# A change to a kernel

A Trainium2 kernel in raw Bass. Each change is traced through the code before it is run; then its result is given, and at the end why.

## The inputs

From the reference program:

~~~python
D_MODEL = 2048
BATCH = 1
SEQ = 256
DEPTH = 2
N_MEM = 256
HEAD_DIM = 128
N_MEM_HEADS = 4
MEM_W = N_MEM_HEADS * HEAD_DIM
MIX_W = D_MODEL - MEM_W
DN_HEADS = MIX_W // HEAD_DIM
DN_CHUNK = 64
CONV_W = 5
GM_GROUPS = MIX_W // HEAD_DIM
GM_CHUNK = 128
FFN_HIDDEN = 4 * D_MODEL
N_MIXERS = 2
N_DN_LAYERS = (DEPTH + 1) // 2
N_GM_LAYERS = DEPTH // 2
DN_IN = 4 * MIX_W + 4 * DN_HEADS + MEM_W
GM_IN = 2 * MIX_W + MEM_W
RMS_EPS = 1e-6
L2_EPS = 1e-6
kernel_name = "bidir_hybrid_deltanet_gmlp_memxattn"
_drawn_inputs = setup_inputs
def setup_inputs(seed: int = 0) -> dict:
    key = jax.random.key(seed)
    ks = jax.random.split(key, 24)
    f32 = jnp.float32
    nrm = lambda k, shape, scale: jax.random.normal(k, shape, f32) * scale
    gain = lambda k, shape: 1.0 + 0.05 * jax.random.normal(k, shape, f32)
    dt = jnp.exp(jax.random.uniform(ks[5], (N_DN_LAYERS, 2, DN_HEADS), f32)
                 * (np.log(0.1) - np.log(0.001)) + np.log(0.001))
    return {
        "x": nrm(ks[0], (BATCH, SEQ, D_MODEL), 1.0),
        "mem": nrm(ks[1], (BATCH, N_MEM, D_MODEL), 1.0),
        "mem_norm_g": gain(ks[2], (D_MODEL,)),
        "tok_norm_g": gain(ks[3], (DEPTH, D_MODEL)),
        "dn_w_in": nrm(ks[4], (N_DN_LAYERS, D_MODEL, DN_IN), D_MODEL ** -0.5),
        "dn_conv_w": nrm(ks[6], (N_DN_LAYERS, CONV_W, 3 * MIX_W), CONV_W ** -0.5),
        "dn_a_log": jnp.log(jax.random.uniform(ks[7], (N_DN_LAYERS, 2, DN_HEADS), f32, 1.0, 16.0)),
        "dn_dt_bias": dt + jnp.log(-jnp.expm1(-dt)),
        "dn_out_norm_g": gain(ks[8], (N_DN_LAYERS, HEAD_DIM)),
        "gm_w_in": nrm(ks[9], (N_GM_LAYERS, D_MODEL, GM_IN), D_MODEL ** -0.5),
        "gm_v_norm_g": gain(ks[10], (N_GM_LAYERS, MIX_W)),
        "gm_w_s": nrm(ks[11], (N_GM_LAYERS, GM_GROUPS, GM_CHUNK, GM_CHUNK), 0.5 * GM_CHUNK ** -0.5),
        "gm_b_s": gain(ks[12], (N_GM_LAYERS, GM_GROUPS, GM_CHUNK)),
        "mem_w_kv": nrm(ks[13], (DEPTH, D_MODEL, 2 * MEM_W), D_MODEL ** -0.5),
        "tok_w_out": nrm(ks[14], (DEPTH, MIX_W + MEM_W, D_MODEL), (MIX_W + MEM_W) ** -0.5),
        "ffn_norm_g": gain(ks[15], (DEPTH, D_MODEL)),
        "ffn_w1": nrm(ks[16], (DEPTH, D_MODEL, FFN_HIDDEN), D_MODEL ** -0.5),
        "ffn_w2": nrm(ks[17], (DEPTH, FFN_HIDDEN, D_MODEL), FFN_HIDDEN ** -0.5),
        "final_norm_g": gain(ks[18], (D_MODEL,)),
    }
def setup_inputs(seed=0):
    import zlib
    import numpy as np
    out = dict(_drawn_inputs(seed))
    spreads = {}
    factors = {'mem_norm_g': 8.0, 'gm_v_norm_g': 21.964, 'gm_b_s': 11.13, 'dn_out_norm_g': 3.748}
    for name, (base, spread) in spreads.items():
        noise = np.random.default_rng([zlib.crc32(name.encode()), seed]).standard_normal(out[name].shape)
        drawn = base * np.exp(spread * noise) if base else spread * noise
        out[name] = __import__('jax').numpy.asarray(drawn.astype(out[name].dtype))
    for name, factor in factors.items():
        out[name] = (out[name] * factor).astype(out[name].dtype)
    return out
~~~

## The kernel

This version passes the check below. Parts that the changes do not touch are left out, as marked.

~~~python
from contextlib import ExitStack
from itertools import chain
import numpy as np
import concourse.bass as bass
from concourse import mybir
F32 = mybir.dt.float32
F32R = mybir.dt.float32r
ACT = mybir.ActivationFunctionType
ALU = mybir.AluOpType
AX = mybir.AxisListType
P = 128
D = 2048
SEQ = 256
HD = 128
NH = 12
MIX = NH * HD
CONV = 5
HID = 8192
NB = 512
KT = D // P
SLABS = 8
STAGE = 22528
SLOTS = 8
EPS = 1e-6
LEVELS = (2, 4, 8, 16, 32, 64)
# ... lines 26 to 32 stand in the diff
    i = np.arange(P)
    upper = i[:, None] <= i[None, :]
    c = np.zeros((P, C_ALL), np.float32)
    c[:, C_ID:C_ID + P] = np.eye(P)
    c[:, C_UP:C_UP + P] = upper
    c[:, C_LO:C_LO + P] = upper.T
    c[:, C_BIGF:C_BIGF + P] = np.where(upper, 0.0, BIG)
    c[:, C_BIGB:C_BIGB + P] = np.where(upper.T, 0.0, BIG)
    first = (i[:, None] % 2 == 1) & (i[None, :] == i[:, None] - 1)
    c[:, C_M1L:C_M1L + P] = -first.astype(np.float32)
    c[:, C_M1T:C_M1T + P] = -first.T.astype(np.float32)
    c[:, C_ONE:C_ONE + P] = 1.0
    j = np.arange(HALF)
# ... lines 46 to 51 stand in the diff
R_FFN = (25, 60)
R_GM = 49
B_QM, B_DN, B_GM = 4, 5, 53
B_OUT = (17, 60)
B_FFN = (21, 64)
# ... lines 57 to 66 stand in the diff
A_DN2 = A_MIX0 + 4
A_MIX0B = A_DN2 + DN_AUX
A_FN0 = A_MIX0B + 2
A_FFN0 = A_FN0 + 8
A_TN1 = A_FFN0 + 32
A_WS = A_TN1 + 8
A_SG = A_WS + 3
A_ATT1 = A_SG + 6
A_MIX1 = A_ATT1 + 12
A_FN1 = A_MIX1 + 6
A_FFN1 = A_FN1 + 8
A_FFN = (A_FFN0, A_FFN1)
assert DN_AUX % 4 == 0
# ... lines 80 to 86 stand in the diff
N_SMALL = 93
def level_aux(l, direction, what):
    return DI + 6 * l + 2 * (l > 1) + {"Y": 0, "XT": 2, "XY": 4}[what] + direction
def encoder_trunk(nc, x, mem, consts, mem_norm_g, tok_norm_g, dn_w_in, dn_conv_w, dn_a_log, dn_dt_bias,
                  dn_out_norm_g, gm_w_in, gm_v_norm_g, gm_w_s, gm_b_s, mem_w_kv, tok_w_out, ffn_norm_g,
                  ffn_w1, ffn_w2, final_norm_g, out):
    ctx = ExitStack()
    sem_of = {}
    def sem(name):
        if name not in sem_of:
            sem_of[name] = ctx.enter_context(nc.semaphore(name))
        return sem_of[name]
    def sb(stack, name, shape, dt=F32):
        return stack.enter_context(nc.sbuf_tensor(name, shape, dt))
    with ctx:
        cst = sb(ctx, "cst", [P, C_ALL])
        dn = ExitStack()
        r1 = sb(dn, "r1", [P, 6192])
        tok = sb(dn, "tok", [P, 3, 2, NB])
        kqT = sb(dn, "kqT", [P, 2, 4, SEQ])
        Y = sb(dn, "Y", [P, 2, 8, P])
        attnT = sb(dn, "attnT", [P, 2, 2, 4, P])
        state_out = sb(dn, "state_out", [P, 2, 2, NB])
        pairY = sb(dn, "pairY", [P, 2, 4, P])
        gall = sb(dn, "gall", [P, 2 * G_ROWS, NH])
# ... lines 112 to 117 stand in the diff
        rs = sb(dn, "rs", [P, 3, 2, 4])
        before = ExitStack()
        wg_both = sb(before, "wg_both", [P, KT, 96], F32R)
        wg_hi, wg_lo = wg_both[:, :, 0:48], wg_both[:, :, 48:96]
        gate_T = sb(before, "gate_T", [P, SEQ])
        before.close()
        projections = sb(dn, "projections", [P, 3 * 2 * NB + 16])
        dn.close()
# ... lines 126 to 140 left out
        stage = sb(ctx, "stage", [P, STAGE])
        w_hi = sb(ctx, "w_hi", [P, SLOTS, NB], F32R)
# ... lines 143 to 162 left out
        zeros = sb(ctx, "zeros", [P, HALF])
        banks = [ctx.enter_context(nc.psum_tensor(f"pair{i}", [P, NB], F32)) for i in range(4)]
        aux = [ctx.enter_context(nc.psum_tensor(f"aux{i}", [P, NB], F32)) for i in range(4)]
# ... lines 166 to 168 left out
        ktok = Y[:].rearrange("p d (m h) i -> p d m (h i)", m=2)
# ... lines 170 to 176 left out
        NT = r1[:, 0:2048].rearrange("p (d m h i) -> p d m h i", d=2, m=2, h=4)
        XL = r1[:, 2048:4096].rearrange("p (d m h i) -> p d m h i", d=2, m=2, h=4)
        XoddT = r1[:, 4096:5120].rearrange("p (d c i) -> p d c i", d=2, c=4)
        XT0 = r1[:, 5120:6144].rearrange("p (m h i) -> p m h i", m=2, h=4)
        Xodd = r1[:, 5120:6144].rearrange("p (d x j) -> p d x j", d=2, x=8)
        Wmat = [XT0, XL[:, 1]]
# ... lines 183 to 190 stand in the diff
        kdec = [by_head(tok[:, 1, d]) for d in range(2)]
        v_tok = [by_head(tok[:, 2, m]) for m in range(2)]
        mem_tok = r1[:, 0:4096].rearrange("p (m d) -> p m d", m=2)
        junk_early = [attnT[:].rearrange("p a b h i -> p (a b h i)"), state_out[:].rearrange("p a b n -> p (a b n)")]
        early = dict(q=r1[:, 4096:5120].rearrange("p (m c) -> p m c", m=2),
                     qT=r1[:, 5120:6144].rearrange("p (h t) -> p h t", h=4),
# ... lines 197 to 202 left out
        ident = cst[:, C_ID:C_ID + P]
        ones = cst[:, C_ONE:C_ONE + P]
# ... lines 205 to 219 left out
        def drained(e, n, rounds=0):
            e.wait_ge(aux_drained[n % 4], rounds + (n // 4 + 2))
# ... lines 222 to 250 left out
        def _(sp):
# ... lines 252 to 277 left out
            sp.dma_start(cst[:, 0:P], consts[:, 0:P]).then_inc(sem("identity_loaded"), 16)
# ... lines 279 to 287 left out
            for half in range(2):
                cols = slice(half * (D // 2), (half + 1) * (D // 2))
# ... lines 290 to 301 left out
            sp.dma_start(cst[:, P:], consts[:, P:]).then_inc(sem("consts_loaded"), 16)
# ... lines 303 to 323 left out
            sp.dma_start(vgain[:], gm_v_norm_g[0:1].broadcast_to([P, MIX])).then_inc(sem("vgain_loaded"), 16)
# ... lines 325 to 329 left out
            sp.dma_start(final_gain, final_norm_g.rearrange("(a d) -> a d", a=1)
                         .broadcast_to([P, D])).then_inc(sem("final_gain_loaded"), 16)
# ... lines 332 to 339 left out
        def _(pe):
# ... lines 341 to 356 left out
            def proj_block(B, R, parity, fill=None, between=None):
                for s in range(SLABS):
                    if fill is not None:
                        drained(pe, fill[s])
# ... lines 361 to 363 left out
            def transposes(n, pieces, rounds=0):
                may_fill(pe, n, rounds)
                for col, src in pieces:
                    w = src.shape[0]
                    t = pe.transpose(aux[n % 4][0:src.shape[1], col:col + w], src, cst[0:w, C_ID:C_ID + w])
                t.then_inc(aux_filled[n % 4], 1)
# ... lines 370 to 372 left out
            def block_steps(B, R, fill=None):
                for s in range(SLABS):
                    if fill is not None:
                        drained(pe, fill[s])
# ... lines 377 to 412 left out
            def gates():
# ... lines 414 to 420 left out
                drained(pe, n)
# ... lines 422 to 426 left out
                pe.wait_ge(sem("consts_loaded"), 16)
                pe.wait_ge(sem("gate_steps"), 9)
                b = aux[n % 4]
                for m in range(2):
                    row = 2 * (G_G + m)
                    for d, c in ((0, C_UP), (1, C_LO)):
                        pe.matmul(b[:, m * 24 + d * 12:m * 24 + d * 12 + 12], cst[:, c:c + P],
                                  gall[:, row + d, :], start=True, stop=True)
                    mm = pe.matmul(b[:, 48 + m * 24:72 + m * 24], ones, gall[:, row:row + 2, :], start=True, stop=True)
                mm.then_inc(aux_filled[n % 4], 1)
                yield
            def attention(layer, n0, R):
# ... lines 439 to 444 left out
                for m in range(2):
                    for hp in range(2):
                        n = n0 + 2 + 2 * m + hp
                        drained(pe, n0 + hp)
# ... lines 449 to 460 left out
                for hp in range(2):
                    n = n0 + 10 + hp
                    drained(pe, n0 + 6 + 2 * hp)
                    drained(pe, n0 + 7 + 2 * hp)
# ... lines 465 to 472 left out
            def deltanet(g, base, rnd):
                bank = lambda n: aux[(base + n) % 4]
                fill = lambda n: may_fill(pe, base + n, rnd)
                have = lambda n: drained(pe, base + n, rnd)
                done = lambda mm, n: mm.then_inc(aux_filled[(base + n) % 4], 1)
                def product(n, lhs, rhs, width, mats, part=slice(0, P)):
                    fill(n)
                    for i in range(mats):
                        mm = pe.matmul(bank(n)[part, i * width:(i + 1) * width], lhs(i), rhs(i), start=True, stop=True)
                    done(mm, n)
                def by_tokens(X, n0):
                    pe.wait_ge(sem("silu_done"), g * 3 + (X + 1))
                    for m in range(2):
                        transposes(base + n0 + m,
                                   [(k * P, conv[X][:, k, m * P:(m + 1) * P]) for k in range(4)], rnd)
                for X in range(3):
                    for m in range(2):
                        pe.wait_ge(result_drained[m], g * 4 + (R_DN + X + 4))
# ... lines 491 to 496 stand in the diff
                yield
                by_tokens(1, DD + 2)
                yield
                yield
                for X in range(2):
                    for m in range(2):
                        have(DD + 2 * X + m)
                    for hp in range(2):
                        pair_transposes(base + DE + 2 * X + hp, tok[:, X], hp, rnd)
# ... lines 506 to 513 stand in the diff
                    have(DE + n)
                for m in range(2):
                    for hp in range(2):
                        n = DG + 2 * m + hp
                        fill(n)
                        for k in range(2):
                            hh = 2 * hp + k
                            mm = pe.matmul(bank(n)[:, k * 256:(k + 1) * 256], kqT[:, 1, hh, m * P:(m + 1) * P],
                                           kqT[:, 0:2, hh, m * P:(m + 1) * P], start=True, stop=True)
                        done(mm, n)
                yield
                yield
                for d in range(2):
                    for m in range(2):
# ... lines 528 to 533 stand in the diff
                    even = lambda c, d: XL[:, d, c // 2, 2 * (c % 2):2 * (c % 2) + 2, :].rearrange(
                        "p h (b two s) -> p h b two s", two=2, s=s)[:, :, :, 0, :]
                    for d in range(2):
                        pe.wait_ge(sem("odd_rows_ready"), g * 2 * len(LEVELS) + (2 * l + d + 1))
                        if l == 0:
                            if d == 0:
# ... lines 540 to 542 left out
                        else:
                            have(level_aux(l - 1, d, "XY"))
                        product(level_aux(l, d, "Y"), lambda c: two_of(NTodd, d, c), lambda c: even(c, d), P, 4)
                    for d in range(2):
                        pe.wait_ge(sem("odd_columns_ready"), g * 2 * len(LEVELS) + (2 * l + d + 1))
                        transposes(base + level_aux(l, d, "XT"),
                                   [(c * P, two_of(Xodd, d, c)) for c in range(4)], rnd)
                    yield
                    for d in range(2):
                        have(level_aux(l, d, "Y"))
                        have(level_aux(l, d, "XT"))
                        product(level_aux(l, d, "XY"), lambda c: XoddT[:, d, c, :], lambda c: pairY[:, d, c, :], P, 4)
                    if l == 1:
# ... lines 556 to 571 stand in the diff
                                lambda i: v_tok[d][:, 2 * hp + i, :], P, 2)
                yield
                for d in range(2):
                    have(DWV + 2 * d)
                    have(DWV + 2 * d + 1)
# ... lines 577 to 581 left out
                for X, n in ((1, DKS), (0, DQS)):
                    for d in range(2):
                        if X == 1:
                            have(DST + d)
                        product(n + d, lambda i: kqT[:, X, i, (1 - d) * P:(2 - d) * P], lambda i: S[:, d, i, :], P, 4)
                yield
                for d in range(2):
                    have(DKS + d)
                    product(DWR + d, lambda i: Wmat[d][:, 1 - d, i, :], lambda i: v_tok[1 - d][:, i, :], P, 4)
                yield
                for d in range(2):
                    have(DWR + d)
# ... lines 594 to 606 left out
            def projection_part(part, t, R):
                for n in range(4):
                    for j, p in enumerate(part):
                        if p < 6:
                            drained(pe, mix_fill[0][p])
                        else:
                            pe.wait_ge(sem("attention_split"), 1)
                        slab(t // 8, t % 8, R + n, (R + n) % 2, 2 * p, xT_hi, xT_lo, j == 0, j == len(part) - 1)
# ... lines 615 to 619 left out
            beside(deltanet(2, A_DN2, 0), projection_part(PART_A, 8 * B_OUT[0], R_OUT[0]), ALONE)
# ... lines 621 to 630 left out
            def ffn(layer, next_steps, next_fill=None):
                for half in range(2):
# ... lines 633 to 642 left out
                    def down(i, c, between):
                        for s in range(16):
                            if s == 4 and between is not None:
                                between()
                            drained(pe, A_FFN[layer] + s, half * 4)
# ... lines 648 to 659 left out
            def mixing():
# ... lines 661 to 665 left out
                for q in range(3):
                    drained(pe, A_WS + q)
# ... lines 668 to 685 left out
            def out_block(n):
                for s in range(SLABS):
                    if s < 6:
                        drained(pe, mix_fill[1][s])
# ... lines 690 to 705 left out
        def _(act):
            def split(B, s):
                for kt in (2 * s, 2 * s + 1):
                    slot = kt % SLOTS
                    act.wait_ge(landed[slot], B * 32 + 16 * (kt // SLOTS + 1))
                    act.activation(w_hi[:, slot], raw[:, slot], ACT.Copy).then_inc(hi_ready, 1)
# ... lines 712 to 733 left out
            def operand_hi(n, p, gain):
                filled(act, n)
                if gain is None:
                    act.activation(xT_hi[:, 2 * p:2 * p + 2, :], pair(n), ACT.Copy).then_inc(sem("xT_hi_ready"), 2)
# ... lines 738 to 757 left out
            drained(act, A_SMALL)
# ... lines 759 to 777 left out
            act.activation(wg_hi[:], wg, ACT.Copy).then_inc(sem("gate_hi"), 1)
# ... lines 779 to 827 left out
            def deltanet(g, base, rnd):
                fil = lambda n: filled(act, base + n, rnd)
                bank = lambda n: aux[(base + n) % 4]
                halves = lambda n: bank(n)[:].rearrange("p (k t) -> p k t", k=2)
                free = lambda ins, n: freed(ins, base + n)
# ... lines 833 to 835 left out
                def squares(X):
                    for m in range(2):
                        n = DD + 2 * X + m
                        fil(n)
                        act.activation(sq[:, 2 * X + m], bank(n)[:].rearrange("p (h i) -> p h i", h=4), ACT.Square
                                       ).then_inc(sem("head_squares"), 1)
                for X in range(3):
                    if X == 2:
                        fil(DA + 5)
                    for n in (2 * X, 2 * X + 1):
                        fil(DA + n)
                        c = 2 * (n % 2)
                        for k in range(2):
                            w = conv_w[:, bass.ds(g * 4 + (CONV // 2 * 36 + X * 12 + c + k), 1)]
                            act.activation(conv[X][:, c + k], halves(DA + n)[:, k], ACT.Copy, scale=w
                                           ).then_inc(sem("centre_tap"), 1)
                        free(act.activation(xpad[X][:, c:c + 2, 2:2 + SEQ], halves(DA + n), ACT.Copy), DA + n)
# ... lines 853 to 863 left out
                for X in range(2):
                    for hp in range(2):
                        n = DE + 2 * X + hp
                        fil(n)
                        free(act.activation(kqT[:, X, 2 * hp:2 * hp + 2, :], halves(n), ACT.Copy), n)
                yield
                for f in range(4):
                    drained(act, base + DF + f, rnd)
                    act.activation(NT[:, f // 2, f % 2], NT[:, f // 2, f % 2], ACT.Exp).then_inc(sem("decay_ready"), 1)
# ... lines 873 to 875 left out
                def odd_rows(s):
                    for d in range(2):
                        act.activation(NTodd[:, d].rearrange("p x (b s) -> p x b s", s=s),
                                       NT[:, d].rearrange("p m h (b two s) -> p (m h) b two s", two=2, s=s)[:, :, :, 1, :],
                                       ACT.Copy).then_inc(sem("odd_rows_ready"), 1)
                for m in range(2):
                    n = DH + 2 + m
# ... lines 883 to 893 stand in the diff
                        if l > 0:
                            drained(act, base + level_aux(l - 1, d, "XY"), rnd)
                        elif d == 0:
                            act.wait_ge(sem("x0_vector"), g * 2 + 2)
                        else:
                            act.wait_ge(sem("x0_pool"), g * 4 + 4)
                        act.activation(Xodd[:, d].rearrange("p x (b s) -> p x b s", s=s),
                                       XL[:, d].rearrange("p m h (b two s) -> p (m h) b two s", two=2, s=s)[:, :, :, 1, :],
                                       ACT.Copy).then_inc(sem("odd_columns_ready"), 1)
                    for d in range(2):
                        n = level_aux(l, d, "XT")
                        fil(n)
                        free(act.activation(XoddT[:, d].rearrange("p c i -> p (c i)"), bank(n)[:], ACT.Copy), n)
                    if l + 1 < len(LEVELS):
                        odd_rows(LEVELS[l + 1])
                    if l == 1:
                        silu(2)
                    yield
                    if l == 1:
                        for m in range(2):
# ... lines 914 to 925 stand in the diff
                    fil(DST + d)
                    free(act.activation(S[:, d], by_head(bank(DST + d)[:]), ACT.Copy), DST + d)
                yield
                yield
                yield
                for d in range(2):
                    drained(act, base + DO2 + d, rnd)
                for m in range(2):
                    act.activation(sq[:, m], by_head(o[:, m]), ACT.Square).then_inc(sem("out_squares"), 1)
# ... lines 935 to 960 left out
            act.activation(xT_hi[:, 12:16, :], moT[0], ACT.Copy).then_inc(sem("xT_hi_ready"), 4)
            beside(deltanet(2, A_DN2, 0), out_part(8 * B_OUT[0], 24), ALONE)
# ... lines 963 to 969 left out
            def hidden(layer, half, it, j):
                for q in range(2):
                    n = A_FFN[layer] + 2 * j + q
                    filled(act, n, half * 4 + it)
                    act.activation(hid_hi[:, bass.ds(it * 8 + (4 * j + 2 * q), 2), :], pair(n), ACT.Copy
# ... lines 975 to 1037 left out
            def out_split():
# ... lines 1039 to 1043 left out
                act.activation(xT_hi[:, 12:16, :], moT[1], ACT.Copy).then_inc(sem("xT_hi_ready"), 4)
# ... lines 1045 to 1060 left out
            for half in range(2):
                t = xn_late[:, 0, half * (D // 2):(half + 1) * (D // 2)]
                act.activation(t, t, ACT.Copy, scale=rstd[:, 0, 0:1]).then_inc(sem("output_ready0"), 1)
        @block.vector
        def _(dve):
# ... lines 1066 to 1094 left out
            def sum_squares(src, junk, m, k=0):
                dve.tensor_tensor_reduce(out=junk, in0=src, in1=src, scale=1.0, scalar=0.0, op0=ALU.mult,
                                         op1=ALU.add, accum_out=stat[:, k, m:m + 1]).then_inc(sem(f"squares_summed{m}"), 1)
# ... lines 1098 to 1113 left out
            def over(v, n):
                return v.unsqueeze(1).broadcast_to([P, n, v.shape[1]])
# ... lines 1116 to 1124 left out
            drained(dve, A_SMALL)
# ... lines 1126 to 1140 left out
            dve.tensor_tensor(wg_lo[:], wg, wg_hi[:].bitcast(F32), ALU.subtract).then_inc(sem("gate_weights_split"), 1)
# ... lines 1142 to 1147 left out
            def gates():
# ... lines 1149 to 1153 left out
                freed(dve.tensor_tensor(gate_T[0:96, :], gate_T[0:96, :], aux[n % 4][0:96, SEQ:], ALU.add), n)
# ... lines 1155 to 1158 left out
                for m in range(2):
                    dve.tensor_scalar(gt[:, m], aux[n % 4][:, m * 96:m * 96 + 48], rstd[:, 0, m:m + 1], None, ALU.mult
                                      ).then_inc(sem("gate_scaled"), 1)
                dve.wait_ge(sem("gate_scaled"), 2)
                for m in range(2):
                    e = dve.scalar_tensor_tensor(out=gt[:, m], in0=aux[n % 4][:, m * 96 + 48:m * 96 + 96],
                                                 scalar=rstd[:, 0, m:m + 1], in1=gt[:, m], op0=ALU.mult, op1=ALU.add)
# ... lines 1166 to 1168 left out
                drained(dve, n)
                dve.wait_ge(sem("gate_rows_loaded"), 32)
                dve.tensor_tensor(gtmp[:, 0], gt[:, :, 0:24], over(rows24[:, 1], 2), ALU.add).then_inc(steps, 1)
                dve.wait_ge(steps, 1)
                dve.tensor_scalar(gtmp[:, 1], gtmp[:, 0], -1.0, None, ALU.mult).then_inc(steps, 1)
# ... lines 1174 to 1179 left out
                dve.tensor_tensor(gtmp[:, 0], gtmp[:, 0], gtmp[:, 4], ALU.add).then_inc(steps, 1)
                dve.wait_ge(steps, 5)
                dve.tensor_tensor(gtmp[:, 0], gtmp[:, 0], over(rows24[:, 0], 2), ALU.mult).then_inc(steps, 1)
                dve.wait_ge(steps, 6)
                gm = lambda a: gall[:, 2 * a:2 * a + 4, :].rearrange("p (m d) h -> p m (d h)", m=2)
                dve.tensor_scalar(gm(G_G), gtmp[:, 0], -1.0, None, ALU.mult).then_inc(steps, 1)
                dve.tensor_scalar(gtmp[:, 3], gtmp[:, 3], 1.0, None, ALU.add).then_inc(steps, 1)
# ... lines 1187 to 1192 left out
                drained(dve, n)
                dve.tensor_copy(gm(G_GC), gx[:, 0:48].rearrange("p (m c) -> p m c", m=2)).then_inc(steps, 1)
                dve.tensor_tensor(gtmp[:, 0].rearrange("p m c -> p (m c)"), gx[:, 48:96], gx[:, 0:48], ALU.subtract
# ... lines 1196 to 1198 left out
                dve.tensor_scalar(gm(G_NEG), gm(G_EGC), -1.0, None, ALU.mult).then_inc(steps, 1)
                yield
            def attention(layer, n0):
                prob = buffers[layer]["prob"]
                yield
                for j in range(4):
# ... lines 1205 to 1209 left out
                    dve.tensor_scalar(nmax[:, 2 * j:2 * j + 2], amax[:, 2 * j:2 * j + 2], -(HD ** -0.5), None, ALU.mult
# ... lines 1211 to 1213 left out
                for j in range(4):
                    drained(dve, n0 + 2 + j)
                dve.reciprocal(arec[:], asum[:]).then_inc(sem("sum_inverse"), 1)
                dve.wait_ge(sem("sum_inverse"), layer + 1)
                for j in range(4):
                    t = prob[:, j // 2, 2 * (j % 2):2 * (j % 2) + 2, :]
                    dve.tensor_tensor(t, t, arec[:, 2 * j:2 * j + 2].unsqueeze(2).broadcast_to([P, 2, SEQ]), ALU.mult
# ... lines 1221 to 1225 left out
            def deltanet(g, base, rnd):
                fil = lambda n: filled(dve, base + n, rnd)
                have = lambda n: drained(dve, base + n, rnd)
                bank = lambda n: aux[(base + n) % 4]
                heads = lambda n: by_head(bank(n)[:])
                free = lambda ins, n: freed(ins, base + n)
                beta = lambda m, d, hh: gs[:, 2 * (G_BETA + m) + d, hh:hh + 1]
                taps = sem("conv_tap")
                def convolve(X, *steps):
                    for i in steps:
                        tap = (0, 1, 3, 4)[i]
                        if i == 0:
                            have(DA + 2 * X)
                            have(DA + 2 * X + 1)
                        for c in range(4):
                            w = conv_w[:, bass.ds(g * 4 + (tap * 36 + X * 12 + c), 1)]
                            if i > 0:
                                dve.wait_ge(taps, g * 48 + (16 * X + 4 * (i - 1) + c + 1))
                            dve.scalar_tensor_tensor(out=conv[X][:, c], in0=xpad[X][:, c, tap:tap + SEQ], scalar=w,
                                                     in1=conv[X][:, c], op0=ALU.mult, op1=ALU.add).then_inc(taps, 1)
                def square_sums(X):
                    for m in range(2):
                        dve.wait_ge(sem("head_squares"), g * 4 + (2 * X + m + 1))
                        dve.tensor_reduce(ss[:, X, m], sq[:, 2 * X + m], AX.X, ALU.add).then_inc(sem("head_sums"), 1)
                    f = float(HD) if X == 0 else 1.0
                    dve.wait_ge(sem("head_sums"), g * 6 + (3 * X + 2))
                    dve.tensor_scalar(ss[:, X], ss[:, X], f, f * EPS, ALU.mult, ALU.add).then_inc(sem("head_sums"), 1)
                def normalise(X):
                    for m in range(2):
# ... lines 1255 to 1260 stand in the diff
                convolve(0, 2, 3)
                yield
                convolve(1, 0, 1)
                yield
# ... lines 1265 to 1276 stand in the diff
                yield
                convolve(2, 1)
# ... lines 1279 to 1286 stand in the diff
                for m in range(2):
                    for hp in range(2):
                        n = DG + 2 * m + hp
                        fil(n)
                        view = bank(n)[:].rearrange("p (k two i) -> p k two i", k=2, two=2)
                        for d in range(2):
                            dve.tensor_tensor(attnT[:, d, m, 2 * hp:2 * hp + 2, :], view[:, :, 0, :],
                                              NT[:, d, m, 2 * hp:2 * hp + 2, :], ALU.mult).then_inc(sem("attn_ready"), 1)
                        dve.wait_ge(sem("attn_ready"), g * 8 + (2 * (2 * m + hp) + 2))
                        for d in range(2):
                            for k in range(2):
                                hh = 2 * hp + k
                                e = dve.scalar_tensor_tensor(out=NT[:, d, m, hh, :], in0=view[:, k, 1, :],
                                                             scalar=beta(m, d, hh), in1=NT[:, d, m, hh, :],
                                                             op0=ALU.mult, op1=ALU.mult)
                                if (d, k) != (1, 1):
                                    e.then_inc(sem("n_part"), 1)
                        free(e, n)
                yield
                yield
                for m in range(2):
                    n = DH + m
                    fil(n)
# ... lines 1310 to 1315 stand in the diff
                    for d in range(2):
                        n = level_aux(l, d, "Y")
                        fil(n)
                        for side in range(2):
                            part = slice(side * HALF, (side + 1) * HALF)
                            e = dve.tensor_tensor(pairY[part, d, :, part], heads(n)[part, :, part],
                                                  mask[part].unsqueeze(1).broadcast_to([HALF, 4, HALF]), ALU.mult)
                            if side == 0:
                                e.then_inc(sem("y_half"), 1)
                        free(e, n)
                    if l == 0:
                        convolve(2, 2)
                    yield
                    for d in range(2):
                        n = level_aux(l, d, "XY")
                        fil(n)
                        t = XL[:, d].rearrange("p m h (b two s) -> p (m h) b two s", two=2, s=s)[:, :, :, 0, :]
                        free(dve.tensor_tensor(t, t, bank(n)[:].rearrange("p (x b s) -> p x b s", x=8, s=s),
                                               ALU.subtract), n)
                    if l == 0:
                        convolve(2, 3)
                    yield
                yield
                def new_values(d, m, n, heads_of=slice(0, 4)):
                    fil(n)
                    k = heads_of.stop - heads_of.start
                    b = gs[:, 2 * (G_BETA + m) + d, heads_of].unsqueeze(2).broadcast_to([P, k, P])
                    free(dve.tensor_tensor(v_new[d][:, heads_of], heads(n)[:, 0:k], b, ALU.mult), n)
                for d in range(2):
                    for hp in range(2):
                        new_values(d, d, DWV + 2 * d + hp, slice(2 * hp, 2 * hp + 2))
                yield
                for d in range(2):
                    fil(DO1 + d)
                    free(dve.tensor_copy(o[:, d], bank(DO1 + d)[:]), DO1 + d)
                yield
                for n, kind in ((DKS, G_NEG), (DQS, G_EGC)):
                    for d in range(2):
                        m = 1 - d
                        fil(n + d)
                        if n == DQS:
                            have(DO1 + m)
                        dst = v_tok[m] if n == DKS else by_head(o[:, m])
                        for i in range(4):
                            e = dve.scalar_tensor_tensor(out=dst[:, i], in0=heads(n + d)[:, i],
                                                         scalar=gs[:, 2 * (kind + m) + d, i:i + 1],
                                                         in1=dst[:, i], op0=ALU.mult, op1=ALU.add)
                            if i < 3:
                                e.then_inc(sem("head_part"), 1)
                        free(e, n + d)
# ... lines 1366 to 1369 left out
                for d in range(2):
                    m = 1 - d
                    fil(DO2 + d)
                    have(DQS + d)
                    free(dve.tensor_tensor(o[:, m], o[:, m], bank(DO2 + d)[:], ALU.add), DO2 + d)
                for m in range(2):
                    dve.wait_ge(sem("out_squares"), g * 2 + (m + 1))
                    dve.tensor_reduce(ss[:, 2, m], sq[:, m], AX.X, ALU.add).then_inc(sem("out_sums"), 1)
                dve.wait_ge(sem("out_sums"), g * 3 + 2)
                dve.tensor_scalar(ss[:, 2], ss[:, 2], 1.0 / HD, EPS, ALU.mult, ALU.add).then_inc(sem("out_sums"), 1)
                yield
                dve.wait_ge(sem("out_rstd"), g + 1)
                for m in range(2):
                    om = by_head(o[:, m])
                    dve.tensor_tensor(om, om, rows(rs[:, 2, m], P), ALU.mult).then_inc(sem("out_normed"), 1)
                for m in range(2):
                    dve.wait_ge(result_drained[m], g * 4 + (R_DN + 3))
                for m in range(2):
                    dve.wait_ge(sem("out_normed"), g * 2 + (m + 1))
                    t = mix[:, m, bass.ds(g * NB, NB)]
                    dve.tensor_tensor(t, o[:, m], t, ALU.mult).then_inc(sem("mixed"), 1)
# ... lines 1391 to 1403 left out
            def out_part(part, t, R):
                for n in range(4):
                    for j in range(len(part)):
                        split((t + 2) // 8, (t + 2) % 8)
                        if j == len(part) - 1:
                            slab_done(dve, t)
                            for m in range(2):
                                v = h[:, m, n * NB:(n + 1) * NB]
                                free_result(dve.tensor_tensor(v, v, banks[2 * ((R + n) % 2) + m][:], ALU.add), m)
# ... lines 1413 to 1417 left out
            dve.tensor_tensor(xT_lo[:, 12:16, :], moT[0], xT_hi[:, 12:16, :].bitcast(F32), ALU.subtract
                              ).then_inc(sem("attention_split"), 1)
            beside(deltanet(2, A_DN2, 0), out_part(PART_A, 8 * B_OUT[0], R_OUT[0]), ALONE)
# ... lines 1421 to 1489 left out
            def mixing():
# ... lines 1491 to 1494 left out
                for m in range(2):
                    dve.scalar_tensor_tensor(out=vg[:, m], in0=vg[:, m], scalar=rstd[:, 1, m:m + 1], in1=vgain[:],
                                             op0=ALU.mult, op1=ALU.mult).then_inc(sem("v_normalised"), 1)
                    yield
                for m in range(2):
                    for q in range(3):
# ... lines 1501 to 1503 left out
                        freed(dve.tensor_tensor(by_head(mix[:, m, q * NB:(q + 1) * NB]), by_head(aux[n % 4][:]),
                                                rows(bias, P), ALU.add), n)
                    yield
            def gate(b):
                for m in range(2):
                    dve.wait_ge(result_drained[m], R_GM + 4 + b + 3)
                for m in range(2):
                    if b == 0:
                        for q in range(3):
                            drained(dve, A_SG + 3 * m + q)
                    t = mix[:, m, b * NB:(b + 1) * NB]
                    dve.tensor_tensor(t, t, ug[:, m, b * NB:(b + 1) * NB], ALU.mult).then_inc(sem("gated"), 1)
# ... lines 1516 to 1519 left out
            def out_split():
                for step, pairs in enumerate(MIX_REFILL):
                    if step == 1:
                        gate(1)
                    if step == 8:
                        gate(2)
                        dve.wait_ge(sem("xT_hi_ready"), 92)
                        dve.tensor_tensor(xT_lo[:, 12:16, :], moT[1], xT_hi[:, 12:16, :].bitcast(F32), ALU.subtract
# ... lines 1528 to 1544 left out
            dve.tensor_reduce(stat[:, 0], parts[:], AX.X, ALU.add).then_inc(sem("final_sums"), 1)
            dve.wait_ge(sem("gained"), 8)
            norm_known(dve, N_FINAL)
            for half in range(2):
                t = xn_late[:, 1, half * (D // 2):(half + 1) * (D // 2)]
                dve.tensor_scalar(t, t, rstd[:, 0, 1:2], None, ALU.mult).then_inc(sem("output_ready1"), 1)
        @block.gpsimd
        def _(pool):
            def inverse_root(dst, src, width, mult, eps, name, first):
                pool.tensor_scalar(dst, src, mult, eps, ALU.mult, ALU.add).then_inc(sem(name), 1)
                pool.wait_ge(sem(name), first + 1)
# ... lines 1556 to 1562 left out
            pool.memset(zeros[:], 0.0).then_inc(sem("filled_constants"), 1)
# ... lines 1564 to 1568 left out
            pool.wait_ge(sem("gate_exps"), 6)
            for hp in range(2):
                drained(pool, A_ATT0 + 10 + hp)
            def deltanet(g, base, rnd):
                fil = lambda n: filled(pool, base + n, rnd)
                have = lambda n: drained(pool, base + n, rnd)
# ... lines 1575 to 1594 stand in the diff
                    pool.tensor_tensor(v_pad[:, :, c:c + 2], z, z, ALU.add).then_inc(sem("v_padded"), 1)
                for X in range(2):
                    pool.wait_ge(sem("head_sums"), g * 6 + (3 * X + 3))
                    pool.tensor_tensor(flat(rs[:, X]), flat(ss[:, X]), neg_half[:], ALU.pow).then_inc(sem("head_rstd"), 1)
                for m in range(2):
                    have(DG + 2 * m)
                    have(DG + 2 * m + 1)
                    dst = XL[:, 1, m]
                    pool.tensor_tensor(dst, NT[:, 1, m], over(cst[:, C_M1L:C_M1L + P]), ALU.mult).then_inc(sem("x0_pool"), 1)
                    pool.wait_ge(sem("x0_pool"), g * 4 + (2 * m + 1))
                    pool.tensor_tensor(dst, dst, over(ident), ALU.add).then_inc(sem("x0_pool"), 1)
                for d in range(2):
                    pool.tensor_tensor(kdec[d], kdec[d], heads(gs[:, 2 * (G_EKD + d) + d, :]), ALU.mult
                                       ).then_inc(sem("kdec_done"), 1)
# ... lines 1609 to 1614 stand in the diff
            def square_hidden(layer, half, it, j):
                for m in range(2):
                    pool.wait_ge(result_drained[m], half * 12 + it * 2 + (R_FFN[layer] + j + 3))
                t = relu[:, j].rearrange("p m n -> p (m n)")
                pool.tensor_tensor(t, t, t, ALU.mult).then_inc(sem("squared"), 1)
            def ffn(layer):
# ... lines 1621 to 1635 left out
def kernel(**inputs):
# ... lines 1637 to 1645 left out
    args["consts"] = nc.dram_tensor("in_consts", (P, C_ALL), F32, kind="ExternalInput").ap()
# ... lines 1647 to 1650 left out
~~~

## The check

Each version is built for the chip and then run in the instruction-level simulator with its race detector on. The run must end, and the outputs must be finite and agree with the reference within bounds. A version can fail by a data race, a semaphore race, a deadlock, NaN or inf, wrong values, a read of memory that it has not written, or a refusal by the build. The simulator fills memory that was never written with NaN and refuses most reads of bytes that still belong to an earlier tile.

## Change 1, to the kernel above

~~~diff
--- before.py
+++ after.py
@@ -26,7 +26,9 @@
 HALF = P // 2
 BIG = 1e30
 C_ID, C_UP, C_LO, C_BIGF, C_BIGB, C_M1L, C_M1T, C_ONE, C_LEV = (0, 128, 256, 384, 512, 640, 768, 896, 1024)
-C_ALL = C_LEV + len(LEVELS) * HALF
+C_DH = C_LEV + len(LEVELS) * HALF
+C_DF = C_DH + 4
+C_ALL = C_DF + 4
 G_G, G_GC, G_EGC, G_EKD, G_BETA, G_NEG = 0, 2, 4, 6, 8, 10
 G_ROWS = 12
 def shape_constants():
@@ -46,6 +48,11 @@
     for n, s in enumerate(LEVELS):
         ok = (i[:, None] % HALF) // s == j[None, :] // s
         c[:, C_LEV + n * HALF:C_LEV + (n + 1) * HALF] = ok
+    for first in (0, 32):
+        for r in range(16):
+            m, d, hh = r // 8, r // 4 % 2, r % 4
+            c[first + r, C_DH + hh] = 1.0
+            c[first + r, C_DF + 2 * d + m] = 1.0
     return c
 R_KV, R_QM, R_DN = 0, 4, 5
 R_OUT = (17, 56)
@@ -57,10 +64,10 @@
 PART_A = (0, 1, 2, 3, 6, 7)
 PART_B = (4, 5)
 A_SMALL, A_MEMN, A_KT, A_XN, A_GATE, A_ATT0, A_DN = 0, 2, 10, 14, 22, 25, 37
-DA, DD, DE, DF, DG, DH, DI = 0, 6, 10, 14, 18, 22, 26
+DA, DGC, DD, DE, DF, DG, DH, DI = 0, 6, 7, 11, 15, 19, 23, 27
 DV = DI + 12
 DFT = DI + 6 * len(LEVELS) + 2
-DWV = DFT + 4
+DWV = DFT + 3
 DST, DO1, DKS, DQS, DWR, DO2 = DWV + 4, DWV + 6, DWV + 8, DWV + 10, DWV + 12, DWV + 14
 DN_AUX = DO2 + 2
 A_MIX0 = A_DN + 2 * DN_AUX
@@ -80,7 +87,7 @@
 REFILL = ((), (0,), (1,), (2,), (3,), (4,), (5,), (), (), (6, 7))
 REFILL_OUT = ((), (), (0,), (1,), (2,), (3,), (), (4,), (5,), (6, 7))
 REFILL_FIRST = ((2,), (3,), (4,), (5,), (6,), (7,))
-ALONE = range(15, 24)
+ALONE = range(16, 25)
 MIX_REFILL = ((), (0,), (1,), (2,), (3,), (), (), (), (), (4,), (5,))
 N_MEM, N_X, N_FFN0, N_TOK1, N_V, N_FFN1, N_FINAL = range(7)
 GN_MEM, GN_TOK, GN_FFN, GN_OUT, GN_BS = 0, 16, 48, 80, 81
@@ -112,6 +119,7 @@
         gs = sb(dn, "gs", [P, 2 * G_ROWS, 4])
         gx = sb(dn, "gx", [P, 96])
         gt = sb(dn, "gt", [P, 2, 48])
+        gc_wide = sb(dn, "gc_wide", [P, P])
         gtmp = sb(dn, "gtmp", [P, 5, 2, 24])
         rows24 = sb(dn, "rows24", [P, 2, 24])
         ss = sb(dn, "ss", [P, 3, 2, 4])
@@ -183,8 +191,8 @@
         S = state_out[:, 0].rearrange("p d (h i) -> p d h i", h=4)
         o = state_out[:, 1]
         NTodd = Y[:, 0].rearrange("p (d x) i -> p d (x i)", d=2).rearrange("p d (x i) -> p d x i", x=8)
-        g_up = Y[:].rearrange("p d (b h) i -> p (d b) h i", b=2)
-        g_big = state_out[:].rearrange("p a b (h i) -> p (a b) h i", h=4)
+        gc_rows = Y[:, 1, 0:4, :]
+        gc_minus = Y[:, 1, 4:8, :]
         sq = attnT[:].rearrange("p a b h i -> p (a b) h i")
         by_head = lambda t: t.rearrange("p (h i) -> p h i", h=4)
         v_new = [by_head(tok[:, 0, d]) for d in range(2)]
@@ -491,6 +499,8 @@
                     for hp in range(2):
                         pair_transposes(base + DA + 2 * X + hp, proj[:, X], hp, rnd)
                     yield
+                pe.wait_ge(sem("gate_columns"), g * 2 + 2)
+                transposes(base + DGC, [(0, gc_wide[:])], rnd)
                 by_tokens(0, DD)
                 yield
                 yield
@@ -506,8 +516,8 @@
                 yield
                 for f in range(4):
                     fill(DF + f)
-                    pe.wait_ge(sem("decay_operands"), g * 8 + (2 * f + 1))
-                    done(pe.matmul(bank(DF + f)[:], ones, g_up[:, f].rearrange("p h i -> p (h i)"),
+                    have(DGC)
+                    done(pe.matmul(bank(DF + f)[:], gc_minus[:, f, :], gc_rows.rearrange("p h i -> p (h i)"),
                                    start=True, stop=True), DF + f)
                 yield
                 for n in range(4):
@@ -528,6 +538,7 @@
                         have(DG + 2 * m)
                         have(DG + 2 * m + 1)
                         transposes(base + DH + 2 * d + m, [(k * P, NT[:, d, m, k, :]) for k in range(4)], rnd)
+                yield
                 yield
                 two_of = lambda t, d, c: t[:, d, 2 * c:2 * c + 2, :].rearrange("p x j -> p (x j)")
                 for l, s in enumerate(LEVELS):
@@ -556,16 +567,15 @@
                         by_tokens(2, DV)
                     yield
                 have(level_aux(len(LEVELS) - 1, 0, "XY"))
-                for m in range(2):
-                    for hp in range(2):
-                        transposes(base + DFT + 2 * m + hp,
-                                   [(k * P, XL[:, 0, m, 2 * hp + k, :]) for k in range(2)], rnd)
+                transposes(base + DFT, [(k * P, XL[:, 0, 0, k, :]) for k in range(4)], rnd)
+                for hp in range(2):
+                    transposes(base + DFT + 1 + hp, [(k * P, XL[:, 0, 1, 2 * hp + k, :]) for k in range(2)], rnd)
+                for m in range(2):
+                    have(DV + m)
                 yield
                 have(level_aux(len(LEVELS) - 1, 1, "XY"))
-                for n in range(4):
+                for n in range(3):
                     have(DFT + n)
-                for m in range(2):
-                    have(DV + m)
                 for d in range(2):
                     for hp in range(2):
                         product(DWV + 2 * d + hp, lambda i: Wmat[d][:, d, 2 * hp + i, :],
@@ -883,11 +893,12 @@
                     fil(n)
                     act.wait_ge(sem("x0_pool"), g * 4 + (2 * m + 1))
                     free(act.activation(NT[:, 1, m].rearrange("p h i -> p (h i)"), bank(n)[:], ACT.Copy), n)
-                for m in range(2):
-                    drained(act, base + DG + 2 * m, rnd)
-                    drained(act, base + DG + 2 * m + 1, rnd)
+                for n in range(4):
+                    drained(act, base + DG + n, rnd)
+                for m in range(2):
                     drained(act, base + DH + 2 + m, rnd)
                 odd_rows(LEVELS[0])
+                yield
                 yield
                 for l, s in enumerate(LEVELS):
                     for d in range(2):
@@ -914,12 +925,13 @@
                             fil(DV + m)
                             free(act.activation(tok[:, 2, m], bank(DV + m)[:], ACT.Copy), DV + m)
                     yield
-                for m in range(2):
-                    for hp in range(2):
-                        n = DFT + 2 * m + hp
-                        fil(n)
-                        free(act.activation(XT0[:, m, 2 * hp:2 * hp + 2, :],
-                                            bank(n)[:, 0:2 * P].rearrange("p (h i) -> p h i", h=2), ACT.Copy), n)
+                fil(DFT)
+                free(act.activation(XT0[:, 0], by_head(bank(DFT)[:]), ACT.Copy), DFT)
+                for hp in range(2):
+                    n = DFT + 1 + hp
+                    fil(n)
+                    free(act.activation(XT0[:, 1, 2 * hp:2 * hp + 2, :],
+                                        bank(n)[:, 0:2 * P].rearrange("p (h i) -> p h i", h=2), ACT.Copy), n)
                 yield
                 yield
                 for d in range(2):
@@ -1255,6 +1267,13 @@
                         n = DD + 2 * X + m
                         dve.wait_ge(sem("head_rstd"), g * 2 + (X + 1))
                         free(dve.tensor_tensor(by_head(tok[:, X, m]), heads(n), rows(rs[:, X, m], P), ALU.mult), n)
+                def decay_rows():
+                    fil(DGC)
+                    spread = lambda part: bank(DGC)[part, 0:P].unsqueeze(1).broadcast_to([16, 4, P])
+                    wide = lambda c, part: cst[part, c:c + 4].unsqueeze(2).broadcast_to([16, 4, P])
+                    top, low = slice(0, 16), slice(32, 48)
+                    dve.tensor_tensor(gc_rows[top], spread(top), wide(C_DH, top), ALU.mult).then_inc(sem("decay_half"), 1)
+                    free(dve.tensor_tensor(gc_minus[low], spread(low), wide(C_DF, low), ALU.mult), DGC)
                 dve.wait_ge(sem("padded"), g * 2 + 2)
                 convolve(0, 0, 1)
                 yield
@@ -1265,12 +1284,13 @@
                 convolve(1, 2)
                 square_sums(0)
                 yield
+                convolve(1, 3)
                 normalise(0)
-                convolve(1, 3)
                 yield
                 dve.wait_ge(sem("v_padded"), g * 2 + 2)
                 convolve(2, 0)
                 yield
+                decay_rows()
                 square_sums(1)
                 yield
                 normalise(1)
@@ -1279,8 +1299,8 @@
                 yield
                 for f in range(4):
                     fil(DF + f)
-                    dve.wait_ge(sem("decay_operands"), g * 8 + (2 * f + 2))
-                    free(dve.tensor_tensor(NT[:, f // 2, f % 2], heads(DF + f), g_big[:, f], ALU.subtract), DF + f)
+                    c = (C_BIGF, C_BIGB)[f // 2]
+                    free(dve.tensor_tensor(NT[:, f // 2, f % 2], heads(DF + f), over(cst[:, c:c + P], 4), ALU.subtract), DF + f)
                 yield
                 dve.wait_ge(sem("decay_ready"), g * 4 + 4)
                 dve.wait_ge(sem("head_sums"), g * 6 + 6)
@@ -1310,6 +1330,7 @@
                     free(dve.tensor_tensor(XL[:, 0, m], heads(n), over(cst[:, C_M1L:C_M1L + P], 4), ALU.mult), n)
                     have(n)
                     dve.tensor_tensor(XL[:, 0, m], XL[:, 0, m], over(ident, 4), ALU.add).then_inc(sem("x0_vector"), 1)
+                yield
                 yield
                 for l, s in enumerate(LEVELS):
                     mask = cst[:, C_LEV + l * HALF:C_LEV + (l + 1) * HALF]
@@ -1575,20 +1596,13 @@
                 heads = lambda v: v.unsqueeze(2).broadcast_to([P, 4, P])
                 over = lambda v: v.unsqueeze(1).broadcast_to([P, 4, P])
                 flat = lambda t: t.rearrange("p m h -> p (m h)")
-                def decay_operands(f):
-                    d, m = f // 2, f % 2
-                    c = (C_UP, C_LO)[d]
-                    pool.tensor_tensor(g_up[:, f], over(cst[:, c:c + P]), heads(gs[:, 2 * (G_G + m) + d, :]), ALU.mult
-                                       ).then_inc(sem("decay_operands"), 1)
-                    c = (C_BIGF, C_BIGB)[d]
-                    pool.tensor_tensor(g_big[:, f], over(cst[:, c:c + P]), heads(gs[:, 2 * (G_GC + m) + d, :]), ALU.add
-                                       ).then_inc(sem("decay_operands"), 1)
                 for c in (0, 2 + SEQ):
                     pool.memset(qk_pad[:, :, :, c:c + 2], 0.0).then_inc(sem("padded"), 1)
                 pool.tensor_copy(gs[:], gall[:, :, bass.ds(g * 4, 4)]).then_inc(sem("group_gates"), 1)
                 pool.wait_ge(sem("group_gates"), g + 1)
-                for f in range(4):
-                    decay_operands(f)
+                gc = gs[:, 2 * G_GC:2 * G_GC + 4, :].rearrange("p r h -> p (r h)")
+                pool.tensor_copy(gc_wide[:, 0:16], gc).then_inc(sem("gate_columns"), 1)
+                pool.tensor_scalar(gc_wide[:, 32:48], gc, -1.0, None, ALU.mult).then_inc(sem("gate_columns"), 1)
                 have(DA + 5)
                 z = zeros[:, 0:2].unsqueeze(1).broadcast_to([P, 4, 2])
                 for c in (0, 2 + SEQ):
@@ -1609,6 +1623,14 @@
                 pool.wait_ge(sem("out_sums"), g * 3 + 3)
                 pool.tensor_tensor(flat(rs[:, 2]), flat(ss[:, 2]), neg_half[:], ALU.pow).then_inc(sem("out_rstd"), 1)
                 pool.wait_ge(sem("mixed"), g * 2 + 2)
+            pool.memset(gc_wide[:], 0.0).then_inc(sem("gate_rows_cleared"), 1)
+            pool.memset(Y[:, 1], 0.0).then_inc(sem("gate_rows_cleared"), 1)
+            pool.wait_ge(sem("consts_loaded"), 16)
+            pool.wait_ge(sem("gate_rows_cleared"), 2)
+            wide = lambda c: cst[:, c:c + 4].unsqueeze(2).broadcast_to([P, 4, P])
+            pool.tensor_copy(gc_rows[32:48], wide(C_DH)[32:48]).then_inc(sem("gate_rows_cleared"), 1)
+            pool.tensor_copy(gc_minus[0:16], wide(C_DF)[0:16]).then_inc(sem("gate_rows_cleared"), 1)
+            pool.wait_ge(sem("gate_rows_cleared"), 4)
             with pool.Fori(0, 2) as g:
                 deltanet(g, A_DN, g * (DN_AUX // 4))
             deltanet(2, A_DN2, 0)
~~~

### Trace

1. The hunks, in order.
   - Constants: C_DH and C_DF, 4 columns each, after C_LEV; filled for rows 0-15 and 32-47.
   - Aux numbering: DGC=6 is inserted, DD..DI move by one, DFT takes 3 fills instead of 4. ALONE becomes 16..24.
   - New SBUF tensor gc_wide [128,128]. g_up and g_big are replaced by gc_rows=Y[:,1,0:4] and gc_minus=Y[:,1,4:8].
   - PE: a transpose of gc_wide into DGC; the DF matmuls use gc_minus and gc_rows; an added yield; DFT is regrouped; the DV waits move up.
   - ACT: DG waits are flattened, a yield is added, DFT evacuation is regrouped.
   - DVE: decay_rows, normalise(0) and convolve(1,3) swapped, DF subtracts BIG constants, a yield is added.
   - Pool: decay_operands is removed, gc_wide columns are written per group, and there is one-time setup before the loop.

2. Aux count. Old: DI=26, DFT=26+36+2=64, DWV=68, DN_AUX=DO2+2=84. New: DI=27, DFT=65, DWV=68, DO2=82, DN_AUX=84. 84%4=0, so the assert holds, and A_DN2=A_MIX0+4 and later bases stay. level_aux: l=0 gives Y 27,28, XT 29,30, XY 31,32. l=1 gives Y 33,34, XT 35,36, XY 37,38. DV=DI+12=39,40. l=2 starts at 27+12+2=41. l=5 ends at 27+30+2+5=64. DFT=65,66,67 and DWV=68. The numbering is contiguous.

3. Does PE issue fills in number order? DA 0-5, DGC 6, by_tokens(0) 7,8, by_tokens(1) at DD+2 = 9,10, DE 11-14, DF 15-18, DG 19-22, DH 23-26, levels, DFT 65, 66, 67, DWV 68-71. It does. The counters aux_filled[n%4] and aux_drained[n%4] need each bank's drains in order as well. Each fill waits for its bank's previous drain through may_fill, whose body is left out but whose use is uniform.

4. Evacuation of DGC. DVE: decay_rows calls fil(DGC), then two tensor_tensors, the last freed. Bank 6%4=2 (base A_DN=37 shifts it uniformly). The next fill of that bank is DD+3=10. DD+3 waits for DGC's drain, so decay_rows must not stand behind DD+3 on DVE. DVE order: normalise(0) handles DD, DD+1 (7,8); then convolve(2,0), decay_rows, square_sums(1). square_sums(1) needs head_squares from ACT on 9 and 10. decay_rows stands before it, so fill 10 can proceed.
   DD+2=9 has predecessor DA+5, drained by ACT. DGC has predecessor DA+2, drained by ACT. DD=7 has predecessor DA+3. DD+1=8 has predecessor DA+4, drained by ACT within X=2, which first needs fil(DA+5), with no dependence on later PE work.
   DE: 11 has predecessor 7, drained by normalise(0).

5. Does the swap of normalise(0) with convolve(1,3) break a wait? normalise(0) waits head_rstd g*2+1 from Pool. Pool waits head_sums g*6+3, and square_sums(0) is already issued. Pool first waits have(DA+5), then issues the two writes that increment v_padded. No dependence on tap 3. convolve(1,3) waits taps g*48+16+4*2+c+1, the completions of its own step 2, and convolve order 1:0,1,2,3 is kept. Between convolve(1,2) and (1,3) no other tap increments. silu(1) waits for tap counts on ACT in left-out lines; the counts are unchanged. In `beside` with group 2 alone, only the yield positions matter.

6. The transposes call. It writes aux[n%4][0:128, 0:128] from gc_wide, w=128, identity cst[0:128]. Output rows 0-15 hold gc columns 0-15, rows 32-47 hold -gc, the rest zeros. Every column of gc_wide is cleared once, with the wait gate_rows_cleared>=2 preceding the later copies in program order. Then per group the copies come after wait 4. Matmul-type transposes of fp32 are exact moves.

7. Meaning. gc = gs[:, 2*G_GC : 2*G_GC+4] flattened "p (r h)", r = 2*m+d because gs row is 2*(G_GC+m)+d. Column index is 8m+4d+h. The constant uses m=r//8, d=r//4%2, hh=r%4, which matches. gc_rows row r, head h = gc_r[i] if hh==h. gc_minus f=2d+m, rows 0-15: 1 if r matches (m,d). Product in rows 0-15: sum over r of 1[r in f]*gc_r[i]*1[hh=h] = gc[f,h,i]. Rows 32-47: gc_rows holds 1[hh=h], gc_minus holds -gc_r[j] for r in f, giving -gc[f,h,j]. Output partition j is the lhs column, output column i: gc_i - gc_j. The old result was sum_k g_k up[k,i] - (BIG + gc_j), which is gc_i - gc_j - BIG. The new subtraction of BIG gives the same. C_BIGF goes with d=0 through f//2. Adding C_BIG to gc at 0 entries was a no-op, so the value agrees. C_DH and C_DF each span c:c+4, within C_ALL.

8. fp32 matmul: at a masked entry the finite value minus 1e30 is fine and exp gives 0. The 96 rows outside are zero from memset(Y[:,1]) in both operands, provided nothing else writes Y[:,1].

9. Who else writes Y? ktok = Y rearranged "p d (m h) i -> p d m (h i)", covering both d. NTodd uses Y[:,0] only. Is ktok written? Its uses lie in left-out lines. Old g_up covered all of Y and was rewritten each group, so ktok could share Y after the decay stage or before. ktok[:,1] overlaps gc_rows and gc_minus: d=1 index covers Y[:,1,0:8]. Name "ktok" sits beside memory-attention views such as early q, qT and mem_tok, all of which alias the deltanet buffers. Shape p,2,2,512: for memory attention, [P, 2(layer), 2(m), 512] fits K tokens before transposing (A_KT=10). So ktok belongs to the early phase, before the deltanet.

10. Then does the one-time memset(Y[:,1]) follow ktok's last read? The setup runs on Pool after `for hp in range(2): drained(pool, A_ATT0 + 10 + hp)`. Aux 35 and 36 are the final attention fills, far past A_KT=10..13. PE's attention had read kT long before, and attention fills n0+10 and n0+11 between them wait on n0+6..9. If the mem V operand sits in Y[:,1], its last PE reader is the attention fill 35/36, whose drain implies completion. Old Pool began writing g_up over the whole Y at the same point, immediately after. So the ordering covers Y[:,1]. state_out early uses are no longer written by Pool, only by later writers.

11. Do later groups preserve the constant rows? decay_rows writes gc_rows[0:16] and gc_minus[32:48]; constants lie in gc_rows[32:48] and gc_minus[0:16]. Pieces are disjoint. Y[:,0] for NTodd lies in d=0. Nothing printed writes Y[:,1] inside deltanet.
    WAR: group g+1's decay_rows overwrites rows read by group g's DF matmuls. DVE evacuated DF of group g through fil before, so it is ordered.

12. gc_wide rewrite for g+1: PE's transpose of g must be done. Pool's tail waits mixed g*2+2, which follows everything. PE waits gate_columns g*2+2: two increments per group, from Pool in order. For g=2 needs 6. Setup increments use a different name.

13. Partition starts. Slices [32:48] and [0:16] start at 0 and 32, legal quadrants. In the DVE op low: in0 PSUM partition 32, in1 cst 32, out 32. Both tops start at 0. One SBUF input each, so the two-input quadrant hazard does not arise. wide(...) on Pool at 32:48 is core 2; source and destination partitions agree.

14. PE visibility. DF waits only have(DGC): the freeing op is the second decay op, while the first increments decay_half, which nobody waits for. Does have(DGC) order the first op's write to gc_rows? DVE is strict FIFO, and in-order completion of consecutive DVE operations is the pattern the level code uses: y_half on side 0, unwaited, and free on side 1, with PE reading both halves. The n_part and head_part increments act alike. An op's completion increment on a FIFO datapath follows its predecessor's.
    Do Pool's constant rows reach PE and DVE? Pool waits gate_rows_cleared 4 before gate_columns increments, PE waits gate_columns, so DF is covered. DVE's write of gc_rows[0:16] after the memset: fil(DGC) follows PE's transpose, which follows gate_columns. Closed.
    DVE reads C_DH of cst: consts_loaded is implied by that chain. C_BIGF likewise.

15. Removed DVE wait on decay_operands before DF: g_big is gone. NT lives in r1[0:2048], aliasing mem_tok and early data; DF fill order covers those as before. Pool no longer writes g_big into state_out, which group g-1's o occupied; the mixed wait remains.
    Removed gs dependence: DVE reads gs through beta in DG and gs reads later, previously ordered by decay_operands. Now gate_columns is waited by PE, which follows group_gates waited on Pool; DVE gets it through DGC. ACT's or DVE's earlier gs use is not printed before that.

16. NTodd and Y[:,0]: the former PE read of g_up in DF had to finish before odd_rows; now no conflict. sq=attnT is written in squares while early junk is long done. XT0/Xodd alias: DFT copies write XT0 over Xodd (r1 5120:6144). XT0[:,0] and XT0[:,1] are Xodd[:,0] and [:,1]. ACT's fil(DFT) follows PE's last XT transposes, read before. Fine.

17. DFT regrouping. fill 65 has m=0, all four heads; after waiting only XY d=0. Content XL[:,0,m] is d=0. 66 and 67 follow XY of 63,64: predecessor of 67 is 63 (XY d=0), and of 65 is 61, 66 is 62. DWV=68 follows 64 (XY d=1), waited. The old DFT+3=67 was similar. by_head covers 512 columns. have(DV+m) moved earlier in PE: ACT drains DV in l=1, long past. v_tok read by DWV is still after it.

18. Bank conflicts and yields. An extra yield is added at the same place in PE, ACT and DVE, and ALONE shifts by one, 9 entries. In PE old yield positions before DH stay equal. Pool has none. `beside` interleaves projection_part with these; the deltanet's own order is intact, and shared counters for slabs are separate. Projection waits on mix_fill drains do not depend on later group-2 steps. DVE's out_part and ACT's out_part interleave at the same indices.

19. PE clock: `have(DGC)` on PE precedes nothing circular: decay_rows needs taps, v_padded and head_rstd, all from earlier work. SBUF: gc_wide adds 512 bytes and cst 32 bytes. gc_wide is allocated in the dn stack before rs, and the phase that shares space after dn.close() must still fit; total cannot be formed. The `before` overlay follows: wg_both and gate_T alias projections, whose addresses all move together. gate_T ends at 6144+1024=7168 bytes, projections at 12352, so gc_wide lies outside both. The dn tensors allocated after gc_wide shift relative to the later-phase buffers overlaying the dn region. An early-phase buffer laid over the dn stack in the left-out lines could meet the gc_wide memset; the memset follows the attention drains, and no printed line shows such an owner.

20. Weighing: the riskiest new access is PE's DF read of gc_rows and gc_minus, mixing Pool's constants with DVE's rows; it is closed by the gate_columns wait and have(DGC). The remaining doubts are unseen aliasing and the space total. The forecast is that the change passes.

Verdict before the run: it passes the check (chance of passing: 77 in 100).

### Result

The version read memory that it had not written, or went out of bounds.

~~~text
RuntimeError: Attempt to read data for sbuf tensor w_hi (id: 38) accessed memory that's potentially conflicting with
  - projections (line 107, 
~~~

## Trying a fix

The message says a read of w_hi meets bytes that projections also holds; line 107 presumably belongs to projections, and the text is cut after it. The printed dn tensors, r1 through projections, took 89920 bytes per partition. After dn.close() the space is reused; stage takes 22528 * 4 = 90112 bytes and w_hi follows, so likely 192 bytes were spare. The new gc_wide, [P, P], adds 512: projections ends at 90432, 320 bytes inside w_hi. The 32 bytes added to cst move both sides equally. The repair has to take back at least 320 bytes. gc_wide uses columns 0:16 and 32:48 only, and decay_rows reads no bank row past 47, so 48 columns, 192 bytes, suffice. Raising STAGE would instead touch left-out views and the space total.

~~~diff
--- before.py
+++ after.py
@@ -120,5 +120,5 @@
         gx = sb(dn, "gx", [P, 96])
         gt = sb(dn, "gt", [P, 2, 48])
-        gc_wide = sb(dn, "gc_wide", [P, P])
+        gc_wide = sb(dn, "gc_wide", [P, 48])
         gtmp = sb(dn, "gtmp", [P, 5, 2, 24])
         rows24 = sb(dn, "rows24", [P, 2, 24])
~~~

The dn tensors then end at 90112 bytes, exactly where stage ends, so projections no longer reaches w_hi. The helper transposes takes its output height from src.shape[1], so it writes 48 partitions of 128 columns, which cover both slices that decay_rows reads. The fit leaves no spare byte, so a padding rule would break it. An unseen alias or a race hidden by the first fault remains possible; the arithmetic still favours a pass. Chance of passing: 80 in 100.

The patched version passed the check.

The run confirms that the try cures the fault: the overrun is gone, and the dropped columns 48 to 127 held zeros, and nothing read the bank rows that the transpose made of them. It gives up no overlap and no part of the change. The patched version was not run on a chip. "The repair has to take back at least 320 bytes" is too strict, since a longer `stage` also parts them; that it would "touch left-out views" is a guess. Line 107 of the changed file is the `return` line of `sb`, through which these tensors are all made, so the number does not single out `projections`; the name in the message does. That `stage` begins where the `dn` tensors begin rests on left-out lines; the failure at 90432 bytes and the pass at 90112 agree with it.

## Why change 1 failed

Here the `dn` tensors share addresses with `stage`, and that is safe while they end inside it. A group that runs past the end of the buffer that covers it meets the next buffer, whose use nothing may have kept apart from it. `STAGE` is a number set by hand and does not follow the `dn` tensors. Before the change the slack under its end protected `w_hi`.

Both tensors are likely in use together: `split` writes `w_hi[:, slot]` for weights, and deltanet, whose `proj` is probably a view of `projections` (the line is left out), runs beside `projection_part`. A chip has no owner check, so one tensor would likely overwrite the other and give wrong values (not run).

The trace in hindsight. Step 19 went wrong: "the phase that shares space after dn.close() must still fit; total cannot be formed." The sum that decides can be formed, since the shapes from `r1` to `projections` and `STAGE` are printed; only the common start of the two is left out. The step counted the 512 bytes of `gc_wide` but compared them with nothing. It then checked the early overlay of `wg_both` and `gate_T`, which lies inside `projections` and is not the tight border.

Step 20 repeats the gap as "unseen aliasing and the space total" and still forecasts a pass.

Step 13 names the wrong core. In a Pool compute instruction the cores are counted from the start partition of the operand, so the copy to `gc_rows[32:48]` runs on the first core and not on "core 2". The slip is harmless here, because `pool.wait_ge(sem("gate_rows_cleared"), 2)` stands between the memsets and the copies, and the wait for 4 stands between the copies and the later Pool instructions.

To carry over. When a change adds a tensor to a stack whose addresses are closed and covered by one buffer of hand-set size, add up every tensor of the stack in bytes and compare the sum with that size.
